# A change to a kernel

A Trainium2 kernel in Tile. Each change is traced through the code before it is run; then its result is given, and at the end why.

## The inputs

From the reference program:

~~~python
D_MODEL = 2048
BATCH = 1
SEQ = 256
DEPTH = 1
CHUNK = 64
Q_BLOCK = 128
D_PLE = 256
EPS = 1e-6
POOL_WIDTH = D_MODEL // 2
POOL_WINDOWS = (2, 4, 8, 16)
POOL_GROUPS = len(POOL_WINDOWS)
POOL_GROUP_WIDTH = POOL_WIDTH // POOL_GROUPS
V_HEAD = 128
MLA_HEADS = (D_MODEL // 2) // V_HEAD
MLA_WIDTH = MLA_HEADS * V_HEAD
QK_NOPE = 128
QK_ROPE = 64
QK_HEAD = QK_NOPE + QK_ROPE
Q_LORA = 512
KV_LORA = 512
ROPE_THETA = 10000.0
MIX_WIDTH = POOL_WIDTH + MLA_WIDTH
IN_COLS = POOL_WIDTH + Q_LORA + KV_LORA + QK_ROPE
PEER_HEADS = 8
PEER_NKEYS = 128
PEER_EXPERTS = PEER_NKEYS * PEER_NKEYS
PEER_DKEY = 256
PEER_HALF = PEER_DKEY // 2
PEER_TOPK = 16
PEER_TOK_BLOCK = 128
N_ATT_HEADS = 8
HEAD_DIM = 128
ATT_WIDTH = N_ATT_HEADS * HEAD_DIM
MOBA_BLOCK = 256
MOBA_TOPK = 3
Q_CHUNK = 128
N_SGU_GROUPS = 8
SGU_GROUP_DIM = 128
SGU_WIDTH = N_SGU_GROUPS * SGU_GROUP_DIM
SGU_CHUNK = 128
IN_WIDTH = 4 * ATT_WIDTH + 3 * SGU_WIDTH + 2 * D_MODEL
NEG_INF = -1e30
def setup_inputs(seed=0):
    out = dict(first_inputs(seed))
    for name, value in second_inputs(seed + 1).items():
        if name != "x":
            out[name + "_2"] = value
    return out
def setup_inputs(seed=0):
    import zlib
    import numpy as np
    out = dict(_drawn_inputs(seed))
    spreads = {}
    factors = {'mix_norm_gain': 3.028,
     'q_lat_gain': 8.0,
     'kv_lat_gain': 6.671,
     'q_norm_gain': 8.0,
     'k_norm_gain': 7.377,
     'ple_norm_gain': 193.078,
     'norm_g_2': 8.0,
     'q_norm_g_2': 34.932,
     'k_norm_g_2': 90.876,
     'sgu_norm_g_2': 24.292,
     'b_spatial_2': 9.861,
     'ffn_norm_gain': 4.114}
    for name, (base, spread) in spreads.items():
        noise = np.random.default_rng([zlib.crc32(name.encode()), seed]).standard_normal(out[name].shape)
        drawn = base * np.exp(spread * noise) if base else spread * noise
        out[name] = __import__('jax').numpy.asarray(drawn.astype(out[name].dtype))
    for name, factor in factors.items():
        out[name] = (out[name] * factor).astype(out[name].dtype)
    return out
~~~

## The kernel

This version passes the check below. Parts that the changes do not touch are left out, as marked.

~~~python
# ... lines 1 to 4 stand in the diff
import concourse.tile as tile
from concourse import mybir
from concourse._compat import with_exitstack
from concourse.masks import make_identity
F32 = mybir.dt.float32
F32R = mybir.dt.float32r
BF16 = mybir.dt.bfloat16
I32 = mybir.dt.int32
U32 = mybir.dt.uint32
AF = mybir.ActivationFunctionType
OP = mybir.AluOpType
AX = mybir.AxisListType.X
EPS = 1e-6
GC1 = math.sqrt(2.0 / math.pi)
GC3 = GC1 * 0.044715
NEG = -3.0e38
# ... lines 21 to 28 stand in the diff
    def add(self, g):
        self.gens.append(g)
    def one(self):
        if not self.gens:
            return 0.0
        try:
            c = next(self.gens[0])
            return 1.0 if c is None else c
        except StopIteration:
            self.gens.pop(0)
            return 0.0
    def run(self, budget):
        self.credit = min(self.credit, 0.0) + budget
        while self.credit > 0 and self.gens:
            self.credit -= self.one()
    def drain(self):
        while self.gens:
            self.one()
        self.credit = 0.0
class Stream:
    def __init__(self):
        self.steps, self.ip, self.im = [], 0, 0
    def prep(self):
        while self.ip < len(self.steps) and self.ip <= self.im + self.steps[self.ip].la:
            if sum(s.nw for s in self.steps[self.im:self.ip + 1]) > WB:
                break
            self.steps[self.ip].prep()
            self.ip += 1
    def adv(self, n, bg=None, budget=1.0):
        for _ in range(n):
            self.prep()
            self.steps[self.im].mm()
            self.im += 1
            if bg is not None:
                bg.run(budget)
def pipelined(stages, n, cost):
    for i in range(n + len(stages) - 1):
# ... lines 66 to 68 left out
        yield cost
@with_exitstack
def tile_kernel(ctx: ExitStack, tc: tile.TileContext, A, out, dbg=None):
    nc = tc.nc
    V, S, T, G, SP = nc.vector, nc.scalar, nc.tensor, nc.gpsimd, nc.sync
    PS = bass.MemoryType.PSUM
    dbg = dbg or {}
    const = ctx.enter_context(tc.tile_pool(name="const", bufs=1))
    wp = ctx.enter_context(tc.tile_pool(name="wp", bufs=1))
    xp = ctx.enter_context(tc.tile_pool(name="xp", bufs=1))
    psp = ctx.enter_context(tc.tile_pool(name="psp", bufs=4, space=PS))
    ctx.enter_context(tc.manual_schedule())
    def raw_tile():
        return wp.tile([128, 2048], F32, tag="raw", name="raw", bufs=3)
    def wh_tile():
        return wp.tile([128, 1024], F32R, tag="wh", name="wh", bufs=WB)
    def wl_tile():
        return wp.tile([128, 1024], F32R, tag="wl", name="wl", bufs=WB)
    def bank(tag):
        return psp.tile([128, 512], F32, tag=tag, name=tag)
# ... lines 89 to 91 left out
    def split(hi, lo, src):
        S.activation(hi, src, AF.Copy)
        V.tensor_tensor(lo, src, hi.bitcast(F32), op=OP.subtract)
    def split_scaled(parts):
        for hi, lo, src, col in parts:
            S.activation(hi, src, AF.Copy, scale=col)
        for hi, lo, src, col in parts:
# ... lines 99 to 103 left out
        V.tensor_scalar(m, ssq, inv, EPS, op0=OP.mult, op1=OP.add)
        V.tensor_scalar(ti, m.bitcast(I32), 1, None, op0=OP.logical_shift_right)
        V.tensor_scalar(y.bitcast(I32), ti, -1.0, 1597463007.0, op0=OP.mult, op1=OP.add)
        yield 0.5
        for _ in range(3):
# ... lines 109 to 113 left out
    ident = const.tile([128, 128], F32, name="ident")
# ... lines 115 to 123 left out
    pt = bank("ms")
# ... lines 125 to 128 left out
    def gains_dma():
# ... lines 130 to 142 left out
        ):
            dst = g2t[r0:r0 + n, :]
# ... lines 145 to 153 left out
        pt = bank("ms")
# ... lines 155 to 160 left out
        return bass.AP(tensor=ap.tensor, offset=ap.offset, ap=[[0, 128], [1, n]])
    junk = const.tile([128, 512], BF16, name="junk")
    strm = Stream()
    bg = Background()
    class GStep:
        def __init__(self, g, k):
            self.g, self.k = g, k
            self.la = 3
            self.nw = 2 if g.ncols > 1024 else 1
        def prep(self):
            g, k = self.g, self.k
            if k % g.kper == 0:
                n = min(g.kper, g.nk - k)
                raw = raw_tile()[:, :n * g.ncols].rearrange("p (k c) -> p k c", k=n)
                if g.blocked:
                    r0 = k // 8 * 1024
                    src = g.W[r0:r0 + 1024].rearrange("(q b i) c -> q i b c", q=4, b=8)
                    for q in range(4):
                        SP.dma_start(raw[32 * q:32 * q + 32],
                                     src[q][:, k % 8:k % 8 + n, g.col0:g.col0 + g.ncols])
                else:
                    src = g.W[(g.k0 + k) * 128:(g.k0 + k + n) * 128, g.col0:g.col0 + g.ncols]
                    SP.dma_start(raw, src.rearrange("(k p) c -> p k c", p=128))
                g.raw = raw
            raw = g.raw[:, k % g.kper, :]
            self.w = []
            cut = g.chunks[0][1] if self.nw == 2 else g.ncols
            for b0, b1 in ((0, cut), (cut, g.ncols))[:self.nw]:
                hi, lo = wh_tile()[:, :b1 - b0], wl_tile()[:, :b1 - b0]
                split(hi, lo, raw[:, b0:b1])
                self.w += [(hi[:, c0 - b0:c0 - b0 + sz], lo[:, c0 - b0:c0 - b0 + sz]) for c0, sz in g.chunks
                           if b0 <= c0 < b1]
        def mm(self):
            g, k = self.g, self.k
            if k == 0:
                g.acc = [[bank(g.tags[c]) for c in range(len(g.chunks))] for tb in range(2)]
            first, last = k == 0, k == g.nk - 1
            for tb in range(2):
                xh, xl = g.lhs(k, tb)
                for c, (c0, sz) in enumerate(g.chunks):
                    hi, lo = self.w[c]
                    o = g.acc[tb][c][:, :sz]
                    T.matmul(o, xh, hi, start=first, stop=False)
                    T.matmul(o, xh, lo, start=False, stop=False)
                    T.matmul(o, xl, hi, start=False, stop=last)
            if last:
                for tb in range(2):
                    for c, (c0, sz) in enumerate(g.chunks):
                        g.evac(tb, c0, sz, g.acc[tb][c][:, :sz])
                if g.after:
                    g.after()
    class Group:
        pass
    C1024 = [(0, 512), (512, 512)]
    def gemm(W, nk, col0, chunks, lhs, evac, k0=0, kper=2, tags=("acc", "acc", "ms"), after=None, blocked=False):
        g = Group()
        g.W, g.nk, g.col0, g.chunks, g.lhs, g.evac, g.k0, g.kper, g.tags, g.after, g.blocked = (
            W, nk, col0, chunks, lhs, evac, k0, kper, tags, after, blocked)
        g.ncols = sum(s for _, s in chunks)
        for k in range(nk):
            strm.steps.append(GStep(g, k))
    xt = {}
    def new_xt():
        xt["h"] = xp.tile([128, 16, 256], F32R, tag="xh", name="xh")
        xt["l"] = xp.tile([128, 16, 256], F32R, tag="xl", name="xl")
    def lhs_pair(hi, lo):
        return lambda k, tb: (hi()[:, k, tb * 128:(tb + 1) * 128], lo()[:, k, tb * 128:(tb + 1) * 128])
    lhs_x = lhs_pair(lambda: xt["h"], lambda: xt["l"])
    home = {}
    def transposed(src, col, hi, lo, j, n=2, blocked=False):
        pt = bank("ms")
# ... lines 232 to 249 left out
    def flat(t):
        return t.rearrange("p a b -> p (a b)")
# ... lines 252 to 261 left out
    pending = {n: [] for n in ssp}
    def squares_gen(name, after=None):
# ... lines 264 to 302 left out
    def ev_h(base, ss=None):
# ... lines 304 to 341 left out
    strm.ip = 1
# ... lines 343 to 345 left out
    X = {}
    def setup_pool():
# ... lines 348 to 356 left out
        for g, w in enumerate((2, 4, 8, 16)):
# ... lines 358 to 360 left out
            for c0, c1 in ((0, 256), (256, 384)):
                b = band[:, g, c0:c1]
                G.affine_select(b, b, pattern=[[1, c1 - c0]], compare_op=OP.is_ge, fill=0.0, base=0,
                                channel_multiplier=-1)
                G.affine_select(b, b, pattern=[[-1, c1 - c0]], compare_op=OP.is_ge, fill=0.0, base=w - 1,
                                channel_multiplier=1)
# ... lines 367 to 371 left out
        for tb in range(2):
# ... lines 373 to 423 left out
    bg.drain()
# ... lines 425 to 435 left out
        for tb in range(2):
# ... lines 437 to 441 left out
    for _ in range(16):
# ... lines 443 to 445 left out
    bg.drain()
# ... lines 447 to 478 left out
        for tb in range(2):
# ... lines 480 to 487 left out
        V.tensor_tensor(dst, x, cb, op=OP.mult)
        V.tensor_tensor(tmp, x, sb, op=OP.mult)
# ... lines 490 to 492 left out
        pt = bank("ms")
# ... lines 494 to 498 left out
        pt = bank("ms")
# ... lines 500 to 513 left out
        for tb in range(2):
# ... lines 515 to 532 left out
        for tb in range(2):
# ... lines 534 to 536 left out
        for tb in range(2):
# ... lines 538 to 540 left out
        for tb in range(2):
# ... lines 542 to 562 left out
    def probs_T(pool, s0, s1):
        pt = bank("ms")
# ... lines 565 to 568 left out
        S.activation(pT, pt[:, 0:384], AF.Copy)
        return pT
    odone = [0]
    def att_gen():
        rq, kv = rqk["rq"], L["kv"]
        sv, nv, pv = {}, {}, {}
        def scores(hd):
            r, i = 64 * (hd % 2), hd // 2
            ps = bank("ms")
            for tb in range(2):
                n = 128 * (tb + 1)
                o = ps[:, tb * 256:tb * 256 + n]
# ... lines 581 to 583 left out
            sv[hd] = [mx.tile([128, 256], F32, tag=f"s{tb}", name=f"s{tb}", bufs=3) for tb in range(2)]
            nv[hd] = [softmax(mx, sv[hd][tb], ps[:, tb * 256:tb * 256 + 128 * (tb + 1)], rq[:, tb, hd:hd + 1], mask1,
# ... lines 586 to 591 left out
        def outs(hd):
            po = bank("ms")
            T.matmul(po[:, 0:256], kv[:, 0, hd, 128:256], pv[hd][:, 0:256], start=True, stop=False)
            T.matmul(po[:, 128:256], kv[:, 1, hd, 128:256], pv[hd][:, 256:384], start=False, stop=True)
            split(ot["h"][:, hd, :], ot["l"][:, hd, :], po[:, 0:256])
            odone[0] = hd + 1
        yield from pipelined((scores, exps, probs, outs), 8, 1.9)
    strm.adv(8, setup, 1.2)
    setup.drain()
# ... lines 601 to 604 left out
    L["wpool"] = raw_tile().rearrange("p (g k c) -> p g k c", g=4, k=2)
    SP.dma_start(L["wpool"], A["w_pool"][0].rearrange("g (k p) c -> p g k c", p=128))
    strm.adv(4, bg, 1.0)
    strm.prep()
    for _ in pool_gen():
        bg.one()
    bg.drain()
# ... lines 612 to 615 left out
    for k in range(8):
        while odone[0] <= k:
            bg.one()
        strm.adv(1, bg, 1.5)
    bg.drain()
    dump("oth", ot["h"].bitcast(F32))
    strm.adv(2)
    new_xt()
    bg.add(xt_gen("ffn", 0, 4))
    bg.add(squares_gen("ffn"))
    strm.adv(6, bg, 1.1)
    bg.drain()
    bg.add(xt_gen("ffn", 4, 8))
# ... lines 629 to 634 stand in the diff
    p2 = ExitStack()
    tk = p2.enter_context(tc.tile_pool(name="tk", bufs=1))
# ... lines 637 to 648 stand in the diff
    def g2(shape, dt=F32, name="g2"):
        return tk.tile(shape, dt, tag="g2", name=name, bufs=5)
    iota = tk.tile([128, 16], F32, name="iota")
    G.iota(iota, pattern=[[1, 16]], base=0, channel_multiplier=0, allow_small_or_imprecise_dtypes=True)
    r_bc = tk.tile([128, 256], F32, name="r_bc")
    iotaf = tk.tile([128, 128], F32, name="iotaf")
    G.iota(iotaf, pattern=[[1, 128]], base=0, channel_multiplier=0, allow_small_or_imprecise_dtypes=True)
    eT = tk.tile([128, 2, 256], F32, name="eT")
    gT = tk.tile([128, 256], F32, name="gT")
    vsel2 = [tk.tile([128, 8, 16], F32, name=f"vsel{s}") for s in range(2)]
    i122 = [[tk.tile([128, 8, 16], F32, name=f"i{s}{b}") for s in range(2)] for b in range(2)]
# ... lines 660 to 665 stand in the diff
        def __init__(self, f):
            self.f = f
            self.nf = NF if f < NFU else 0
            self.nw = 1 if self.nf == 8 else 2
            self.la = 1
            self.uT = None
            steps[f] = self
        def load(self):
            e = self.f * 128
            raw = raw_tile().rearrange("p (g c) -> p g c", g=4)
            src = A["expert_u"][0, e:e + 128, :].rearrange("(g j) (s q c) -> s q j g c", g=4, s=2, q=4)
            for i in range(8):
                s, q = i // 4, i % 4
                SP.dma_start(raw[32 * q:32 * q + 32, :, 256 * s:256 * s + 256], src[s, q])
            self.raw = raw
        def turn(self):
            self.load()
            uT = big.tile([128, 16, 4, 32], F32, tag="uT", name="uT", bufs=2)
            V.transpose(uT.rearrange("p b g j -> p g b j"), self.raw.rearrange("p g (b i) -> p g b i", i=32))
            self.uT = uT.rearrange("p b g j -> p (b g j)")
        def prep(self):
            if self.uT is None:
                self.turn()
            n = (16 - self.nf) * 128 // self.nw
            self.u = []
            for i in range(self.nw):
                hi, lo = wh_tile()[:, :n], wl_tile()[:, :n]
                S.activation(hi, self.uT[:, self.nf * 128 + i * n:self.nf * 128 + (i + 1) * n], AF.Copy)
                self.u.append((hi, lo))
            if self.f + 1 < NE:
                steps[self.f + 1].turn()
            for i, (hi, lo) in enumerate(self.u):
# ... lines 698 to 704 stand in the diff
            for k in range(self.nf, 16):
                hi, lo = self.u[(k - self.nf) // per]
                c = slice((k - self.nf) % per * 128, ((k - self.nf) % per + 1) * 128)
                T.matmul(acc, hi[:, c], xt["h"][:, k, :], start=(k == 0), stop=False)
                T.matmul(acc, hi[:, c], xt["l"][:, k, :], start=False, stop=False)
                T.matmul(acc, lo[:, c], xt["h"][:, k, :], start=False, stop=(k == 15))
            u_finish()
            a = t1(F32, "ga")
            S.activation(a, acc, AF.Square)
            V.scalar_tensor_tensor(a, a, GC1 / GC3, acc, op0=OP.add, op1=OP.mult)
            pend.append((self.f, acc, a))
    pend = []
    def u_finish():
        if not pend:
            return
# ... lines 720 to 776 stand in the diff
        S.dma_start(sk[:, 8:16], A["sub_k2"][0].rearrange("h n d -> n h d"))
        yield
        pt = bank("ms")
        for tb in range(2):
            T.transpose(pt[:, tb * 128:(tb + 1) * 128], rr["ffn"][:, tb:tb + 1].to_broadcast([128, 128]), ident)
        V.tensor_copy(r_bc, pt[:, 0:256])
        yield
        yield
        yield
        for j in range(4):
            pt = bank("ms")
            for i in range(4):
                T.transpose(pt[:, i * 128:(i + 1) * 128], sk[:, 4 * j + i, :], ident)
            S.activation(skT[:, 4 * j:4 * j + 4, :].rearrange("p a b -> p (a b)"), pt, AF.Copy)
            yield
    def p_gen():
        pin = g2([128, 2, 256], name="pin")
        S.dma_start(pin, A["p"][0, 0].rearrange("(b p) c -> p b c", p=128))
        PP["h"] = g2([128, 2, 256], F32R, "pph")
        PP["l"] = g2([128, 2, 256], F32R, "ppl")
        yield 3.0
        pt = bank("ms")
        for kk in range(2):
            for tb in range(2):
                T.transpose(pt[:, kk * 256 + tb * 128:kk * 256 + (tb + 1) * 128],
                            pin[:, tb, kk * 128:(kk + 1) * 128], ident)
        split(flat(PP["h"]), flat(PP["l"]), pt)
        yield
    def scores_gen(grp):
        for h2 in range(2):
            qT = []
            for i in range(2):
                hd = 2 * h2 + i
                pt = bank("ms")
                for side in range(2):
                    for tb in range(2):
                        c0 = hd * 256 + side * 128
                        T.transpose(pt[:, side * 256 + tb * 128:side * 256 + (tb + 1) * 128],
                                    pq2[grp][:, tb, c0:c0 + 128], ident)
                t = g2([128, 2, 256], name="qT")
                S.activation(t.rearrange("p a b -> p (a b)"), pt, AF.Copy)
                qT.append(t)
                yield 0.5
            for tb in range(2):
                ps = bank("ms")
                for i in range(2):
                    for side in range(2):
# ... lines 824 to 833 stand in the diff
        V.max_index(idx[:, 0:8], vals[:, 0:8], src)
        V.match_replace(tmp, vals[:, 0:8], src, NEG)
        V.max(vals[:, 8:16], tmp)
        V.max_index(idx[:, 8:16], vals[:, 8:16], tmp)
    def topk_pair(tb, h0, s):
        vsel, i12, csel = vsel2[tb], i122[tb], csel2[tb]
        for i in range(2):
            hd = h0 + i
            v12 = tk.tile([128, 2, 16], F32, tag="v12", name="v12", bufs=2)
            ix = tk.tile([128, 2, 16], U32, tag="ix", name="ix", bufs=2)
            for side in range(2):
                top16(v12[:, side], ix[:, side], s[:, 2 * i + side, :], 128)
                S.activation(i12[side][:, hd, :], ix[:, side], AF.Copy)
                yield 1.05
            cand = g2([128, 16, 16], name="cand")
            V.tensor_tensor(cand, v12[:, 0][:, :, None].to_broadcast([128, 16, 16]),
                            v12[:, 1][:, None, :].to_broadcast([128, 16, 16]), op=OP.add)
            top16(vsel[:, hd], csel[:, hd], cand.rearrange("p a b -> p (a b)"), 256)
            yield 2.1
# ... lines 853 to 860 stand in the diff
            else:
                V.tensor_scalar(rc, ci, 15, None, op0=OP.bitwise_and)
            V.tensor_copy(rf.rearrange("p a b -> p (a b)"), rc)
            for h2 in range(4):
                oh = g2([128, 2, 16, 16], name="oh")
                hs = slice(2 * h2, 2 * h2 + 2)
                V.tensor_tensor(oh, rf[:, hs][:, :, :, None].to_broadcast([128, 2, 16, 16]),
                                iota[:, None, None, :].to_broadcast([128, 2, 16, 16]), op=OP.is_equal)
                V.tensor_tensor(oh, oh, i12[side][:, hs][:, :, None, :].to_broadcast([128, 2, 16, 16]), op=OP.mult)
                V.tensor_reduce(esel[side][:, 32 * h2:32 * h2 + 32].rearrange("p (a b) -> p a b", a=2), oh, AX, OP.add)
                yield 1.9
        g3 = gsel.rearrange("p (a b) -> p a b", a=8)
        V.tensor_tensor(g3, vsel, vsel[:, :, 0:1].to_broadcast([128, 8, 16]), op=OP.subtract)
        S.activation(gsel, gsel, AF.Exp)
        sm = tk.tile([128, 8], F32, tag="sm", name="sm", bufs=2)
        V.tensor_reduce(sm, g3, AX, OP.add)
        V.reciprocal(sm, sm)
        V.scalar_tensor_tensor(g3, g3, 0.5, sm[:, :, None].to_broadcast([128, 8, 16]), op0=OP.mult, op1=OP.mult)
        yield 4.0
        pt = bank("ms")
        for i, src in enumerate((esel[0], esel[1], gsel)):
            T.transpose(pt[:, i * 128:(i + 1) * 128], src, ident)
        tt = slice(tb * 128, (tb + 1) * 128)
        S.activation(eT[:, 0, tt], pt[:, 0:128], AF.Copy)
        S.activation(eT[:, 1, tt], pt[:, 128:256], AF.Copy, scale=-1.0)
        S.activation(gT[:, tt], pt[:, 256:384], AF.Copy)
        dump(f"e1_{tb}", esel[0])
        dump(f"e2_{tb}", esel[1])
        dump(f"g_{tb}", gsel)
        yield
    def gate_gen(t0, cost):
        def one_hots(b):
            o1 = tk.tile([128, 4, 128], F32, tag="o1", name="o1", bufs=3)
            o2 = tk.tile([128, 4, 128], F32, tag="o2", name="o2", bufs=3)
            for j in range(4):
                t = 4 * b + j
                S.activation(o2[:, j], iotaf, AF.Square, bias=eT[:, 1, t:t + 1])
# ... lines 898 to 924 stand in the diff
            V.tensor_tensor(x[k], xt["h"][:, k, :].bitcast(F32), xt["l"][:, k, :].bitcast(F32), op=OP.add)
            V.tensor_tensor(x[k], x[k], r_bc, op=OP.mult)
        def parts(k):
            split(xt["h"][:, k, :], xt["l"][:, k, :], x.pop(k))
        x = {}
        yield from pipelined((scaled, parts), 16, 1.0)
    strm.adv(2)
    for _ in range(4):
        bg.one()
        strm.adv(1)
    bg.drain()
    bg.add(sk_gen())
    xs = Background()
    xs.add(xs_gen())
    for k in range(6, 16):
        bg.one()
        if k >= 8:
            xs.one()
            if k == 15:
                xs.one()
        strm.adv(1)
    bg.drain()
# ... lines 947 to 969 stand in the diff
            S.activation(t, ps, AF.Tanh, scale=rhalf[:, tb:tb + 1])
            c = base + c0
            gated.append((t, pp[:, tb, c:c + sz], h[:, tb, c:c + sz]))
            pending["n2"].append((tb, c))
        return f
    gated = []
    def add_gated():
        for t, proj, d in gated:
            V.scalar_tensor_tensor(t, t, 1.0, proj, op0=OP.add, op1=OP.mult)
# ... lines 979 to 987 stand in the diff
    def t8(dt=F32):
        return b8.tile([128, 2048], dt, tag="b8", name="b8", bufs=9)
    B = {}
    def nat(n):
        return B[n].rearrange("p (b c) -> p b c", b=2)
    def get(n, tb):
        return B[n].rearrange("p (b h d) -> p b h d", b=2, d=128)[:, tb]
    def ev_plain(n):
        def f(tb, c0, sz, ps):
            if n not in B:
                B[n] = t8()
            S.activation(nat(n)[:, tb, c0:c0 + sz], ps, AF.Copy, scale=r2[:, tb:tb + 1])
        return f
    def ev_tanh(n):
        def f(tb, c0, sz, ps):
            if n not in B:
                B[n] = t8()
            S.activation(nat(n)[:, tb, c0:c0 + sz], ps, AF.Tanh, scale=r2h[:, tb:tb + 1])
        return f
    def gelu_gen(n):
        for tb in range(2):
            for c in range(2):
                x = nat(n)[:, tb, c * 512:(c + 1) * 512]
                a = b8.tile([128, 512], F32, tag="ga2", name="ga2", bufs=3)
# ... lines 1012 to 1018 left out
    def silu_gen(n):
        for tb in range(2):
            for c in range(2):
                x = nat(n)[:, tb, c * 512:(c + 1) * 512]
                a = b8.tile([128, 512], F32, tag="ga2", name="ga2", bufs=3)
# ... lines 1024 to 1026 left out
    def head_ss(n):
        for tb in range(2):
            for c in range(2):
                a = b8.tile([128, 512], F32, tag="ga2", name="ga2", bufs=3)
                S.activation(a, nat(n)[:, tb, c * 512:(c + 1) * 512], AF.Square)
                V.tensor_reduce(ss8[:, tb, 4 * c:4 * c + 4], a.rearrange("p (h d) -> p h d", d=128), AX, OP.add)
    def qstat_gen():
        head_ss("q")
        yield
        yield from rms_gen(flat(rq2), flat(ss8), 16, 1.0 / 128)
        V.tensor_scalar(flat(rq2), flat(rq2), 128 ** -0.5, None, op0=OP.mult)
        yield
    def kstat_gen():
        head_ss("k")
        yield
        yield from rms_gen(flat(rk2), flat(ss8), 16, 1.0 / 128)
        for tb in range(2):
            V.tensor_tensor(get("k", tb), get("k", tb), rk2[:, tb][:, :, None].to_broadcast([128, 8, 128]), op=OP.mult)
            yield
    def ws_gen():
# ... lines 1047 to 1052 left out
        for j in range(2):
# ... lines 1054 to 1058 left out
            G.affine_select(d, d, pattern=[[0, 4], [1, 128]], compare_op=OP.is_ge, fill=0.0, base=0,
                            channel_multiplier=-1)
            yield
    def att2_gen():
        B["att"] = t8()
        for hd in range(8):
# ... lines 1065 to 1072 left out
            ps = bank("ms")
# ... lines 1074 to 1093 left out
    TT = {}
    def to_T(n, src, scale):
        TT[n + "h"], TT[n + "l"] = t8(F32R), t8(F32R)
        hi, lo = (TT[n + x].rearrange("p (k t) -> p k t", k=8) for x in "hl")
# ... lines 1098 to 1110 left out
        for tb in range(2):
# ... lines 1112 to 1120 left out
        V.tensor_scalar(flat(rv2), flat(rv2), 0.5, None, op0=OP.mult)
        yield
        for tb in range(2):
# ... lines 1124 to 1127 left out
    def sgu_gen():
        for tb in range(2):
            for g4 in range(2):
                pt = bank("ms")
# ... lines 1132 to 1139 left out
                c = slice(g4 * 512, (g4 + 1) * 512)
# ... lines 1141 to 1143 left out
        yield from to_T("b", "ub", 0.25)
    def on(*gens):
        def f():
            for g in gens:
                bg.add(g())
        return f
    W2 = A["w_in_2"][0]
    for n, i, ev, after in (
        ("q", 0, ev_plain, on(qstat_gen)),
        ("k", 1, ev_plain, on(kstat_gen)),
        ("v", 2, ev_plain, on(att2_gen)),
        ("za", 3, ev_plain, on(lambda: silu_gen("za"))),
        ("vb", 5, ev_plain, on(lambda: gelu_gen("vb"), vnorm_gen, ya_gen)),
# ... lines 1157 to 1162 left out
    ):
        gemm(W2, 16, 1024 * i, C1024, lhs_x, ev(n), after=after)
    def ev_ya(i):
        def f(tb, c0, sz, ps):
            d = nat(f"ga{i}")[:, tb, c0:c0 + sz]
            V.scalar_tensor_tensor(d, d, 1.0, ps, op0=OP.add, op1=OP.mult)
        return f
    def ev_yb(i):
        def f(tb, c0, sz, ps):
            d = nat(f"gb{i}")[:, tb, c0:c0 + sz]
            a = nat(f"ga{i}")[:, tb, c0:c0 + sz]
            V.scalar_tensor_tensor(d, d, 1.0, ps, op0=OP.add, op1=OP.mult)
            V.tensor_tensor(a, a, d, op=OP.add)
        return f
    def pair_T(n):
        return lhs_pair(lambda: TT[n + "h"].rearrange("p (k t) -> p k t", k=8),
                        lambda: TT[n + "l"].rearrange("p (k t) -> p k t", k=8))
    for i in range(2):
        gemm(A["w_proj_a_2"][0], 8, 1024 * i, C1024, pair_T("a"), ev_ya(i))
        gemm(A["w_proj_b_2"][0], 8, 1024 * i, C1024, pair_T("b"), ev_yb(i), tags=("ms", "ms"))
    def ev_out(base):
        def f(tb, c0, sz, ps):
            d = h[:, tb, base + c0:base + c0 + sz]
            V.scalar_tensor_tensor(d, ps, 0.5, d, op0=OP.mult, op1=OP.add)
            SP.dma_start(out[0, tb * 128:(tb + 1) * 128, base + c0:base + c0 + sz], d)
# ... lines 1188 to 1199 stand in the diff
    strm.adv(1)
    bg.one()
    strm.adv(1)
    bg.add(squares_gen("ple", lambda: V.tensor_scalar(rhalf, rr["ple"], 0.5, None, op0=OP.mult)))
    strm.adv(15, bg)
    bg.drain()
    strm.adv(1)
    bg.add(xt_gen("n2", 0, 4))
    strm.adv(1)
    for j in range(4):
        strm.adv(2)
        bg.one()
    bg.add(squares_gen("n2"))
    strm.adv(6, bg)
    bg.drain()
    strm.adv(1)
    bg.add(xt_gen("n2", 4, 8))
    p2.close()
# ... lines 1218 to 1221 left out
    b8 = p3.enter_context(tc.tile_pool(name="b8", bufs=1))
# ... lines 1223 to 1227 left out
    G.memset(mask2, 0.0)
    G.affine_select(mask2[:, 128:256], mask2[:, 128:256], pattern=[[-1, 128]], compare_op=OP.is_ge, fill=-1e30,
                    base=0, channel_multiplier=1)
# ... lines 1231 to 1233 left out
    for j in range(4):
        bg.one()
        strm.adv(1)
    bg.drain()
# ... lines 1238 to 1240 left out
    bg.drain()
    if "att" in dbg:
        dump("q2", nat("ga0"))
    def merged_gen(i, j0, j1):
        for j in range(j0, j1):
            pt = bank("ms")
            for kk in range(2):
                for tb in range(2):
                    k = 2 * j + kk
                    T.transpose(pt[:, kk * 256 + tb * 128:kk * 256 + (tb + 1) * 128],
                                nat(f"ga{i}")[:, tb, k * 128:(k + 1) * 128], ident)
            k0 = 8 * i + 2 * j
            split(flat(xt["h"][:, k0:k0 + 2, :]), flat(xt["l"][:, k0:k0 + 2, :]), pt)
# ... lines 1254 to 1259 left out
    bg.drain()
# ... lines 1261 to 1264 left out
    bg.drain()
# ... lines 1266 to 1286 left out
~~~

## The check

Each version is built for the chip and then run in the instruction-level simulator with its race detector on. The run must end, and the outputs must be finite and agree with the reference within bounds. A version can fail by a data race, a semaphore race, a deadlock, NaN or inf, wrong values, a read of memory that it has not written, or a refusal by the build. The simulator fills memory that was never written with NaN and refuses most reads of bytes that still belong to an earlier tile. Tile gives a tile its slot at its first write; tiles of one tag take their slots in the order in which the code first writes them, while other ready work may be reordered; a deadlock over slots is found when the kernel is built. The race detector takes semaphore waits and drains, with what follows from them, as order. Queue order serves between TensorE's matmuls and transposes, except in the row-tile case below; on another engine it does not order a compute instruction's write after an earlier compute instruction's read, whatever the distance. It also counts as data races, when nothing orders them, two engines on one PSUM bank and 32-partition quadrant, reads included; two matmuls from different row tiles of one tiling mode into one bank and quadrant; and two Pool instructions in which different Q7 cores both read or both write the same 16 partitions, the cores being counted from each operand's start partition. A wait on an engine's compute instruction covers its earlier compute instructions. Most reads of SBUF or PSUM bytes last written under another tensor's name are refused, padding included.

## Change 1, to the kernel above

~~~diff
--- before.py
+++ after.py
@@ -1,4 +1,5 @@
 import math
+from itertools import islice
 from contextlib import ExitStack
 import numpy as np
 import concourse.bass as bass
@@ -21,8 +22,8 @@
 NE = 128
 WB = 4
 NF = 8
-NFU = 48
-BUD = 2.3
+NFU = 84
+WA, WB0, WB1 = 82, 27, 111
 class Background:
     def __init__(self):
         self.gens, self.credit = [], 0.0
@@ -629,6 +630,9 @@
     bg.add(squares_gen("ffn", nothing))
     p1.close()
     dump("h1", h)
+    dr = ctx.enter_context(tc.tile_pool(name="dr", bufs=1, space=bass.MemoryType.DRAM))
+    hD = dr.tile([128, 2, 2048], F32, name="hD")
+    SP.dma_start(hD, h)
     if "stop1" in dbg:
         bg.drain()
         return
@@ -637,12 +641,10 @@
     home["gath"] = tk
     big = p2.enter_context(tc.tile_pool(name="big", bufs=1))
     GB = big.tile([128, NE, 64], F32, name="GB")
-    pq2 = [GB[:, 32 * i:32 * i + 32, :].rearrange("p a b -> p (a b)").rearrange("p (b c) -> p b c", b=2)
-           for i in range(2)]
+    pq2 = [h[:, :, 1024 * i:1024 * i + 1024] for i in range(2)]
     skT = GB[:, 64:96, :].rearrange("p a b -> p (a b)").rearrange("p (s n) -> p s n", s=16)
-    dr = p2.enter_context(tc.tile_pool(name="dr", bufs=1, space=bass.MemoryType.DRAM))
-    actD = dr.tile([NE, 128, 256], F32, name="actD")
-    gD = dr.tile([4, 128, NE * 64], F32, name="gD")
+    AG = dr.tile([NE * 128, 512], F32, name="AG")
+    listD = dr.tile([NE * 128, 1], F32, name="listD")
     xf = big.tile([128, NF, 256], F32, name="xf")
     def t1(dt, name):
         return tk.tile([128, 256], dt, tag="t1", name=name, bufs=5)
@@ -660,6 +662,17 @@
     csel2 = [tk.tile([128, 8, 16], U32, name=f"csel{s}") for s in range(2)]
     esel = [tk.tile([128, 128], F32, name=f"e{s}") for s in range(2)]
     gsel = tk.tile([128, 128], F32, name="gsel")
+    pcol = tk.tile([128, 1], F32, name="pcol")
+    G.iota(pcol, pattern=[[0, 1]], base=0, channel_multiplier=1, allow_small_or_imprecise_dtypes=True)
+    idf = tk.tile([128, 128], F32, name="idf")
+    G.iota(idf, pattern=[[128, 128]], base=0, channel_multiplier=1, allow_small_or_imprecise_dtypes=True)
+    posU = tk.tile([128, 128], U32, name="posU")
+    listI = tk.tile([128, 128], U32, name="listI")
+    flag = tk.tile([1, 4], F32, name="flag")
+    flagI = tk.tile([1, 1], I32, name="flagI")
+    gap = tk.tile([1, 1], F32, name="gap")
+    ubank = [bank("acc") for _ in range(3)]
+    cnt = bank("acc")
     PP = {}
     steps = {}
     class UStep:
@@ -698,7 +711,7 @@
                 V.tensor_tensor(lo, self.uT[:, self.nf * 128 + i * n:self.nf * 128 + (i + 1) * n], hi.bitcast(F32),
                                 op=OP.subtract)
         def mm(self):
-            acc = bank("acc")[:, 0:256]
+            acc = ubank[self.f % 3][:, 0:256]
             for k in range(self.nf):
                 T.matmul(acc, self.uT[:, k * 128:(k + 1) * 128], xf[:, k, :], start=(k == 0), stop=False)
             per = (16 - self.nf) // self.nw
@@ -720,57 +733,62 @@
         f, x, a = pend.pop()
         S.activation(a, a, AF.Tanh, scale=GC3)
         V.scalar_tensor_tensor(a, a, 1.0, x, op0=OP.add, op1=OP.mult)
-        G.dma_start(actD[f], a)
+        G.dma_start(AG[f * 128:f * 128 + 128, 0:256], a)
     class VStep:
         la = 1
         nw = 2
         acc = None
-        def __init__(self, f):
-            self.f = f
+        def __init__(self, b, tbs, first, last, rest=False):
+            self.b, self.tbs, self.first, self.last, self.rest = b, tbs, first, last, rest
         def prep(self):
-            f = self.f
-            raw = raw_tile()[:, 0:2048]
-            SP.dma_start(raw, A["expert_v"][0, f * 128:f * 128 + 128, :])
-            a = t1(F32, "va")
-            SP.dma_start(a, actD[f])
-            i = f // 4 % 3
-            g = GB[:, 16 * i:16 * i + 16, :].rearrange("p a b -> p (a b)").rearrange("p (g c) -> p g c", g=4)
-            if f % 4 == 0:
-                SP.dma_start(g, gD[:, :, 64 * f:64 * f + 256].rearrange("g e c -> e g c"))
-            c = 64 * (f % 4)
-            a3 = a.rearrange("p (g c) -> p g c", g=4)
-            V.tensor_tensor(a3, a3, g[:, :, c:c + 64], op=OP.mult)
+            idx = bass.IndirectOffsetOnAxis(ap=listI[:, self.b:self.b + 1], axis=0)
+            ag = tk.tile([128, 512], F32, tag="o1", name="ag", bufs=3)
+            G.indirect_dma_start(out=ag, out_offset=None, in_=AG[:, :], in_offset=idx)
+            if self.rest:
+                raw = big.tile([128, 2048], F32, tag="uT", name="rest", bufs=2)
+            else:
+                raw = raw_tile()[:, 0:2048]
+            G.indirect_dma_start(out=raw, out_offset=None, in_=A["expert_v"][0], in_offset=idx)
+            c = slice(128 * self.tbs[0], 128 * self.tbs[-1] + 128)
+            V.tensor_tensor(ag[:, c], ag[:, c], ag[:, 256 + c.start:256 + c.stop], op=OP.mult)
             ph = t1(F32R, "ph")
             pl = t1(F32R, "pl")
-            split(ph, pl, a)
+            split(ph[:, c], pl[:, c], ag[:, c])
             self.p = (ph, pl)
             self.w = []
             for c in range(2):
-                hi, lo = wh_tile()[:, :1024], wl_tile()[:, :1024]
+                if self.rest:
+                    hi, lo = [xt[n].rearrange("p k t -> p (k t)")[:, c * 1024:(c + 1) * 1024] for n in "hl"]
+                else:
+                    hi, lo = wh_tile()[:, :1024], wl_tile()[:, :1024]
                 split(hi, lo, raw[:, c * 1024:(c + 1) * 1024])
                 self.w += [(hi[:, i * 512:(i + 1) * 512], lo[:, i * 512:(i + 1) * 512]) for i in range(2)]
         def mm(self):
-            first, last = self.f == 0, self.f == NE - 1
-            if first:
+            if VStep.acc is None:
                 VStep.acc = [[bank("acc" if tb == 0 else "ms") for c in range(4)] for tb in range(2)]
             ph, pl = self.p
-            for tb in range(2):
+            for tb in self.tbs:
                 t = slice(tb * 128, (tb + 1) * 128)
+                first, last = tb in self.first, tb in self.last
                 for c in range(4):
                     o = VStep.acc[tb][c]
                     T.matmul(o, ph[:, t], self.w[c][0], start=first, stop=False)
                     T.matmul(o, ph[:, t], self.w[c][1], start=False, stop=False)
                     T.matmul(o, pl[:, t], self.w[c][0], start=False, stop=last)
-            if last:
-                for tb in range(2):
-                    for c in range(4):
-                        d = h[:, tb, c * 512:(c + 1) * 512]
-                        V.tensor_tensor(d, VStep.acc[tb][c], d, op=OP.add)
-                        pending["ple"].append((tb, c * 512))
+    def v_order():
+        both = list(range(WB0, WA))
+        one = [x for ab in zip(range(WB0), range(WA, WA + WB0)) for x in ab] + list(range(WA + WB0, WB1))
+        out, nb, no = [], 0, 0
+        while nb < len(both) or no < len(one):
+            if no >= len(one) or nb * len(one) <= no * len(both) and nb < len(both):
+                out.append((both[nb], (0, 1)))
+                nb += 1
+            else:
+                out.append((one[no], (0,) if one[no] < WA else (1,)))
+                no += 1
+        return out
     for f in range(NE):
         strm.steps.append(UStep(f))
-    for f in range(NE):
-        strm.steps.append(VStep(f))
     def sk_gen():
         sk = raw_tile().rearrange("p (a b) -> p a b", a=16)
         S.dma_start(sk[:, 0:8], A["sub_k1"][0].rearrange("h n d -> n h d"))
@@ -824,10 +842,12 @@
                         T.matmul(ps[:, (2 * i + side) * 128:(2 * i + side + 1) * 128],
                                  qT[i][:, side, tb * 128:(tb + 1) * 128],
                                  skT[:, side * 8 + 4 * grp + 2 * h2 + i, :], start=True, stop=True)
-                s = g2([128, 4, 128], name="sc")
-                S.activation(s.rearrange("p a b -> p (a b)"), ps, AF.Copy)
+                S.activation(pq2[grp][:, tb, h2 * 512:h2 * 512 + 512], ps, AF.Copy)
                 yield 0.5
-                yield from topk_pair(tb, 4 * grp + 2 * h2, s)
+    def pairs_gen(tb, grp):
+        for h2 in range(2):
+            s = pq2[grp][:, tb, h2 * 512:h2 * 512 + 512].rearrange("p (a b) -> p a b", a=4)
+            yield from topk_pair(tb, 4 * grp + 2 * h2, s)
     def top16(vals, idx, src, n):
         tmp = g2([128, 256], name="mr")[:, :n]
         V.max(vals[:, 0:8], src)
@@ -853,8 +873,8 @@
     def topk_gen(tb):
         vsel, i12, csel = vsel2[tb], i122[tb], csel2[tb]
         ci = csel.rearrange("p a b -> p (a b)")
-        rc = tk.tile([128, 128], U32, tag="rc", name="rc", bufs=2)
-        rf = tk.tile([128, 8, 16], F32, tag="rf", name="rf", bufs=2)
+        rc = tk.tile([128, 128], U32, tag="rc", name="rc", bufs=1)
+        rf = tk.tile([128, 8, 16], F32, tag="rf", name="rf", bufs=1)
         for side in range(2):
             if side == 0:
                 V.tensor_scalar(rc, ci, 4, None, op0=OP.logical_shift_right)
@@ -898,27 +918,110 @@
                 V.tensor_scalar(o1[:, j], iotaf, eT[:, 0, t:t + 1], gT[:, t:t + 1], op0=OP.is_equal, op1=OP.mult)
             S.activation(flat(o2), flat(o2), AF.Relu, scale=-1.0, bias=1.0)
             return o1, o2
-        def products(oh):
+        def products(b, oh):
             acc = bank("ms")
             o1, o2 = oh
             for j in range(4):
                 T.matmul(acc[:, j * 128:(j + 1) * 128], o2[:, j], o1[:, j], start=True, stop=True)
+            for j in range(4):
+                t = (4 * b + j) % 128
+                T.matmul(cnt[:, 128 * tb:128 * tb + 128], o2[:, j].bitcast(BF16)[:, 1::2], o1[:, j].bitcast(BF16)[:, 1::2],
+                         start=(t == 0), stop=(t == 127))
             return acc
         def place(b, acc):
             S.activation(GB[:, :, 4 * b:4 * b + 4], acc.rearrange("p (t f) -> p f t", t=4), AF.Copy)
-        b0 = t0 // 4
+        tb, b0 = t0 // 128, t0 // 4
         ohs = []
         for i in range(2):
             ohs.append(one_hots(b0 + i))
             yield cost
         for b in range(16):
-            acc = products(ohs.pop(0))
+            acc = products(b0 + b, ohs.pop(0))
             if b < 14:
                 ohs.append(one_hots(b0 + b + 2))
             yield cost
             place(b, acc)
-        S.dma_start(gD[t0 // 64], flat(GB))
-        yield 4.0
+    def store_gen(t0, cost):
+        dst = AG.rearrange("(f e) c -> e f c", e=128)
+        for i in range(16):
+            S.dma_start(dst[:, 8 * i:8 * i + 8, 256 + t0:320 + t0], GB[:, 8 * i:8 * i + 8, :])
+            yield cost
+    def lists_gen():
+        wt = g2([128, 1024], BF16, "wt")
+        V.memset(wt[:, 0:384], 0.0)
+        V.memset(wt[:, 512:896], 1.0)
+        V.tensor_scalar(wt[:, 384:512], iotaf, pcol, None, op0=OP.is_gt)
+        ab = t1(BF16, "ab")
+        V.tensor_scalar(ab, cnt[:, 0:256], 0.0, None, op0=OP.is_gt)
+        a, b = ab[:, 0:128], ab[:, 128:256]
+        cls = g2([128, 4, 128], BF16, "cls")
+        V.tensor_tensor(cls[:, 1], a, b, op=OP.mult)
+        V.tensor_tensor(cls[:, 0], a, cls[:, 1], op=OP.subtract)
+        V.tensor_tensor(cls[:, 2], b, cls[:, 1], op=OP.subtract)
+        V.tensor_tensor(cls[:, 3], a, cls[:, 2], op=OP.add)
+        V.tensor_scalar(cls[:, 3], cls[:, 3], -1.0, 1.0, op0=OP.mult, op1=OP.add)
+        pt = bank("ms")
+        for c in range(4):
+            T.matmul(pt[:, c:c + 1], cls[:, c], wt[:, 512:513], start=True, stop=True)
+        tot = t1(BF16, "tot")
+        V.tensor_copy(tot[:, 0:4], pt[:, 0:4])
+        ps = bank("ms")
+        T.matmul(ps, wt[:, 384:512], cls.rearrange("p a b -> p (a b)"), start=True, stop=False)
+        for c in range(4):
+            T.matmul(ps, tot[:, c:c + 1].to_broadcast([128, 128]), wt[:, 384 - 128 * c:896 - 128 * c],
+                     start=False, stop=(c == 3))
+        q = g2([128, 4, 128], name="q")
+        V.tensor_tensor(q, cls, ps.rearrange("p (a b) -> p a b", a=4), op=OP.mult)
+        pf = t1(F32, "pf")
+        V.tensor_reduce(pf[:, 0:128], q.rearrange("p a b -> p b a"), AX, OP.add)
+        V.tensor_copy(posU, pf[:, 0:128])
+        V.tensor_scalar(flag[:, 0:1], ps[0:1, 128:129], float(WB0 * 128), None, op0=OP.is_lt)
+        V.tensor_scalar(flag[:, 1:2], ps[0:1, 256:257], float(WA * 128), None, op0=OP.is_gt)
+        V.tensor_scalar(flag[:, 2:3], ps[0:1, 384:385], float(WB1 * 128), None, op0=OP.is_gt)
+        V.tensor_tensor(flag[:, 0:1], flag[:, 0:1], flag[:, 1:2], op=OP.add)
+        V.tensor_tensor(flagI, flag[:, 0:1], flag[:, 2:3], op=OP.add)
+        yield 3.0
+        for f in range(NE):
+            i = G.indirect_dma_start(out=listD[:, :], out_offset=bass.IndirectOffsetOnAxis(ap=posU[:, f:f + 1], axis=0),
+                                     in_=idf[:, f:f + 1], in_offset=None)
+            tc.declare_no_dep(i.ins, group="list", reason="the rows written are all different")
+            tc.add_to_no_dep_group("list", i.ins)
+            G.memset(gap, 0.0)
+            if f % 6 == 5:
+                yield 1.0
+        lt = t1(F32, "lt")
+        SP.dma_start(lt[:, 0:128], listD.rearrange("(b p) o -> b (p o)", p=128))
+        yield
+        pt = bank("ms")
+        T.transpose(pt[:, 0:128], lt[:, 0:128], ident)
+        V.tensor_copy(listI, pt[:, 0:128])
+        yield
+    def both_gen(a, b, na, nb):
+        a, b = iter(a), iter(b)
+        live = True
+        while live:
+            live = False
+            for it, n in ((a, na), (b, nb)):
+                for _ in range(n):
+                    c = next(it, None)
+                    if c is not None:
+                        live = True
+                        yield c
+    def chain(*gens):
+        for g in gens:
+            yield from g
+    def peer_gen():
+        yield from chain(pairs_gen(0, 0), scores_gen(1), pairs_gen(0, 1), topk_gen(0))
+        rest = chain(pairs_gen(1, 0), pairs_gen(1, 1), topk_gen(1))
+        yield from gate_gen(0, 1.2)
+        yield from both_gen(store_gen(0, 0.1), islice(rest, 14), 1, 1)
+        yield from gate_gen(64, 1.2)
+        yield from both_gen(store_gen(64, 0.1), rest, 1, 2)
+        yield from gate_gen(128, 1.2)
+        yield from store_gen(128, 0.6)
+        yield from gate_gen(192, 1.2)
+        yield from both_gen(store_gen(192, 0.1), lists_gen(), 1, 2)
+        yield from p_gen()
     def xs_gen():
         def scaled(k):
             x[k] = xf[:, k, :] if k < NF else t1(F32, "xs")
@@ -947,23 +1050,28 @@
     bg.add(scores_gen(0))
     for k in range(8):
         xs.one()
-        strm.adv(1, bg, 0.5)
-    strm.adv(8, bg, 1.3)
-    bg.add(scores_gen(1))
-    bg.add(topk_gen(0))
-    bg.add(topk_gen(1))
-    strm.adv(NFU, bg, BUD)
-    for t0 in range(0, 256, 64):
-        bg.add(gate_gen(t0, 0.9))
-    bg.add(p_gen())
-    strm.adv(NE - NFU, bg, 1.15)
+        strm.adv(1, bg, 0.7)
     bg.drain()
+    bg.add(peer_gen())
+    strm.adv(8, bg, 2.0)
+    strm.adv(NFU, bg, 2.2)
+    strm.adv(NE - NFU, bg, 2.0)
     u_finish()
-    pp = None
+    bg.drain()
+    pp = GB[:, 0:64, :].rearrange("p a b -> p (a b)").rearrange("p (b c) -> p b c", b=2)
     def ev_pp(base):
         def f(tb, c0, sz, ps):
             S.activation(pp[:, tb, base + c0:base + c0 + sz], ps, AF.Copy, scale=0.5)
         return f
+    lhs_pp = lhs_pair(lambda: PP["h"], lambda: PP["l"])
+    gemm(A["w_ple_proj"][0], 2, 0, C1024, lhs_pp, ev_pp(0), tags=("ms", "ms"))
+    vs = v_order()
+    seen = [[i for i, (b, tbs) in enumerate(vs) if tb in tbs] for tb in range(2)]
+    for i, (b, tbs) in enumerate(vs):
+        strm.steps.append(VStep(b, tbs, [tb for tb in range(2) if seen[tb][0] == i],
+                                [tb for tb in range(2) if seen[tb][-1] == i]))
+    NV = len(vs)
+    gemm(A["w_ple_proj"][0], 2, 1024, C1024, lhs_pp, ev_pp(1024))
     def ev_gate(base):
         def f(tb, c0, sz, ps):
             t = g2([128, 512], name="gt")
@@ -979,9 +1087,6 @@
             V.tensor_tensor(d, d, t, op=OP.add)
         gated.clear()
     rhalf = small("rhalf", 2)
-    lhs_pp = lhs_pair(lambda: PP["h"], lambda: PP["l"])
-    for i in range(2):
-        gemm(A["w_ple_proj"][0], 2, 1024 * i, C1024, lhs_pp, ev_pp(1024 * i))
     for i in range(2):
         gemm(A["w_ple_gate"][0], 16, 1024 * i, C1024, lhs_x, ev_gate(1024 * i), after=add_gated)
     r2 = rr["n2"]
@@ -1188,12 +1293,23 @@
         return f
     for i in range(2):
         gemm(A["w_out_2"][0], 16, 1024 * i, C1024, lhs_x, ev_out(1024 * i), tags=(("acc", "ms")[i],) * 2)
-    strm.adv(NE)
+    SP.dma_start(h, hD)
+    strm.adv(1 + NV)
+    with tc.If(nc.values_load(flagI[0:1, 0:1], min_val=0, max_val=3) > 0):
+        for tb, blocks in ((0, list(range(WA, NE))), (1, list(range(WB0)) + list(range(WB1, NE)))):
+            for b in blocks:
+                v = VStep(b, (tb,), [], [tb], True)
+                v.prep()
+                v.mm()
+    for tb in range(2):
+        for c in range(4):
+            d = h[:, tb, c * 512:(c + 1) * 512]
+            V.tensor_tensor(d, VStep.acc[tb][c], d, op=OP.add)
+            pending["ple"].append((tb, c * 512))
     dump("h2", h)
     if "stop2" in dbg:
         return
-    pp = GB[:, 0:64, :].rearrange("p a b -> p (a b)").rearrange("p (b c) -> p b c", b=2)
-    strm.adv(2)
+    strm.adv(1)
     new_xt()
     bg.add(xt_gen("ple", 0, 8))
     bg.one()
~~~

### Trace

1. Hunks in order.
- `islice` import; `NFU` 48 to 84; new `WA, WB0, WB1 = 82, 27, 111`.
- DRAM pool `dr` moves to `ctx`; `h` is saved to `hD`.
- `pq2` moves from `GB` into `h`; `actD`, `gD` become `AG` [16384, 512] and `listD` [16384, 1].
- New tiles `pcol`, `idf`, `posU`, `listI`, `flag`, `flagI`, `gap`; four long-lived "acc" banks: `ubank[0..2]`, `cnt`.
- `UStep.mm` uses `ubank[f % 3]`; `u_finish` writes `AG[..., 0:256]`.
- `VStep` gathers `AG` and `expert_v` rows by `listI`, tag "o1"; `v_order` picks the blocks.
- Scores are written back into `pq2`; `pairs_gen` split off; `rc`, `rf` to `bufs=1`.
- `products` adds bf16 matmuls into `cnt`; `store_gen`, `lists_gen`, `peer_gen` are new.
- First `w_ple_proj` gemm moves before the V steps with tags "ms", the second after them.
- `h` restored, `tc.If` on `flagI`, final add into `h` moved out of `mm`.

2. "acc" slots, `bufs=4`. `ubank` and `cnt` are first written at U steps 0, 1, 2 and in the first `products`. Does the query gemm still hold the tag then? Its four banks are released by its evacuation, traced in `strm.adv(8, bg, 2.0)` before U step 0. Is `cnt` written during those 8 steps? Their budget is 16; `pairs_gen(0, 0)` alone costs 2 × 2 × (2 × 1.05 + 2.1) = 16.8, so `gate_gen` starts later. Afterwards `VStep.acc[0]` takes four "acc" slots; `ubank` ends at `u_finish()` and `cnt` at `V.tensor_scalar(ab, cnt[:, 0:256], ...)`, both traced before `bg.drain()` returns. No cycle.

3. "ms" slots around the first projection gemm. `strm.adv(1 + NV)` looks one short: two gemm steps plus NV = 55 + 56 = 111 V steps make 113. The rest is covered by `strm.adv(1)` after the `If`? Count: the stream holds pp0 k0, pp0 k1, V0..V110. `adv(112)` runs pp0 k0, k1 and V0..V109, leaving V110, unless an earlier count runs ahead. Earlier counts: the query gemm is advanced 2 + 4 + 10 = 16, then 8 + 8 = 16, so 32 steps, and `NFU + (NE - NFU)` = 128. The passing code used the same totals, with `strm.adv(NE)` followed by the add inside the last V step, so no offset exists there unless hidden.

4. Is step 3 right about what `adv(NE)` in the U phase can do? At that time only U steps follow in the list, 128 of them, so `im` stands at pp0 k0 when `strm.adv(1 + NV)` starts. Totals afterwards: old code advanced `NE` + 2 and then the printed `adv(1)`, `adv(1)`; with 4 projection steps, the old `adv(2)`, `adv(1)`, `adv(1)` ran all four, then `adv(15)` and `adv(1)` the 16 steps of the first gate gemm. New code: 2 + 111 + 2 = 115 steps against (1 + 111) + 1 + 1 + 1 = 115. The total agrees, so there is no hidden advance, and the `If` and the add are traced after 112 steps, with V110 not yet multiplied.

5. Check NV by hand. `both = range(27, 82)` has 55 entries. `one` zips 0..26 with 82..108, 54 entries, plus 109, 110: 56. `vs` has 111 entries; `NV = len(vs)` = 111. In the step list the gemm adds `nk` = 2 steps before the loop over `vs`. So index 112 from the start of this phase (counting from 0: pp k0 = 0, pp k1 = 1, V_i = i + 2) is V110, and `adv(112)` runs indices 0..111, up to V109. Step 3 stands.

6. Which block is V110? The rule takes `both` when `nb * 56 <= no * 55`. Trips: (0,0) both 27; (1,0) one 0; (1,1) 56 > 55, one 82; (1,2) both 28; (2,2) 112 > 110, one; (2,3) both. In general both[nb] is taken at no = nb + 1, as 56nb <= 55(nb + 1) for nb <= 55. both[54] is taken at no = 55; then nb = 55 and one[55] = 110 comes last. V110 is block 110 for tb 1, and V109 is block 81 for both halves.

7. What then happens to V110? After the add, `strm.adv(1)` runs `VStep.mm` with tb 1: twelve matmuls with `start=False` into `VStep.acc[1][c]`. The add `V.tensor_tensor(d, VStep.acc[tb][c], d, op=OP.add)` was traced earlier, so Tile orders those writes after the read. Nothing reads the banks again. Block 110's contribution to tokens 128..255 is dropped unless the block is empty for them.

8. What does block 110 hold? `lists_gen` sorts the 16384 experts by class: a only, both, b only, neither. `ps[0, 128]`, `ps[0, 256]`, `ps[0, 384]` are the class starts; the flag is raised for start3 > 111 × 128 = 14208. Each half makes 128 × 128 = 16384 picks. Under uniform picks an expert is unused by both halves with probability e^-2 = 0.135, so start3 is about 14167 with spread near 40; start1 is 0.2325 × 16384 = 3810 (above 3456), start2 is 10357 (below 10496). Block 110 covers positions 14080..14207, so about 87 of its rows would be b-only experts with live gates. With skewed routing fewer experts are used and the block may be all class 3, where gates are zero. The `If` body covers 111..127 for tb 1, never 110.

9. Does the total in step 4 rest on unseen lines? The lines between `new_xt()` and `strm.adv(15, bg)` appear in the diff's context and the listing: `bg.one()`, `strm.adv(1)`, `bg.one()`, `strm.adv(1)`. So after the `If` three advances run V110, pp1 k0, pp1 k1; before the change they had `adv(2)` first. The count holds as printed. One look-ahead check: with `la = 3` and `nw = 1`, `prep` only loads weights, it runs no matmul.

10. Correction to steps 3 to 9: is index 0 still pending? `strm.adv` is not called between `bg.drain()` and `strm.adv(1 + NV)` in printed lines; lines 1157 to 1162 are tuple rows. The 32 query steps assume the stream is level at `strm.adv(2)`; lines 612 to 615 and earlier counts are partly left out. An offset there would have shifted the old code equally, and old `adv(NE)` then `dump("h2")` fits a level stream. No correction follows.

11. Build order of the `If`. Tiles `VStep.acc` are used before, inside and after the block; V110's `prep` is traced before it (`la = 1`, 2 + 2 <= `WB`), holding `ph`, `pl` (2 of 5 "t1" slots), while rest steps use two more and `xt`, not `wh`. The slots suffice. On the chip, matmuls after `stop=True` on tb 0 inside the block still accumulate; the Trainium skill, "PSUM — Partial Sum Buffer", gives the last flag no effect.

12. `cnt`. tb 1's `start=True` clears bank bits, but tb 0's 128 matmuls are all issued first and data stays. bf16 counts in `tot` are at most 128, exact; prefix sums are fp32.

13. Scatter. 128 DMAs into `listD` under `declare_no_dep`; positions form a permutation of 0..16383, so rows differ, indices are unique per DMA as "DMA: Bandwidth & Descriptors" demands, and all rows are written. Whether the read into `lt` waits for all of them depends on builder behaviour not printed. `G.memset(gap, 0.0)` repeats writes on one engine and one core.

14. `AG` columns 0:256 come from 128 `u_finish` calls, 256:512 from four `store_gen` calls; `GB`'s `skT` is last read by `scores_gen(1)` before the first `place`.

15. Weighing. No printed line forces a race or refusal, though the scatter and the `If` leave room for one. The dropped step 110 is certain in the trace, and thresholds set just around the uniform estimates suggest the block is live. Against that, only some 87 expert rows are lost, and bounds may absorb it. Wrong values are the likelier end.

Verdict before the run: it gives wrong values (chance of passing: 36 in 100).

### Result

The version deadlocked.

~~~text
DeadlockException: Deadlock detected!
Tile ph_18060 (needed by I-18050, BassTileConditionalBlock from kernel.py::1298) is waiting for a slot of tag 't1' of pool 'tk' (bufs=5); only 2 of that tag's slots are held (by ph_18000, pl_18001), but this control-flow block can't start until as many are free as its body uses.
If the tiles on a line above must be live at the same time, raise bufs= for their tag or give some of them another tag.
  line 1399, in kernel: with tile.TileContext(nc) as tc:
~~~

## Trying a fix

The message says that the `tc.If` body needs all 5 "t1" slots while `ph_18000` and `pl_18001` hold 2. The body builds 46 + 27 + 17 = 90 rest steps, each with `ph` and `pl`, so it reuses the whole tag. With two projection steps and `NV` = 111, `strm.adv(1 + NV)` multiplies up to V109. Before V109's `mm`, `la = 1` and 2 + 2 <= `WB` let V110's `prep` write the two held tiles. Their last reads are V110's matmuls, traced after the block by the next `strm.adv(1)`. Steps 3 to 8 hold on that missing advance, which the change brought in. The repair here runs V110 before the `If`; more slots alone would leave its product out of the add. The later advance moves forward, keeping the total.

~~~diff
--- before.py
+++ after.py
@@ -1295,5 +1295,5 @@
         gemm(A["w_out_2"][0], 16, 1024 * i, C1024, lhs_x, ev_out(1024 * i), tags=(("acc", "ms")[i],) * 2)
     SP.dma_start(h, hD)
-    strm.adv(1 + NV)
+    strm.adv(2 + NV)
     with tc.If(nc.values_load(flagI[0:1, 0:1], min_val=0, max_val=3) > 0):
         for tb, blocks in ((0, list(range(WA, NE))), (1, list(range(WB0)) + list(range(WB1, NE)))):
@@ -1310,5 +1310,4 @@
     if "stop2" in dbg:
         return
-    strm.adv(1)
     new_xt()
     bg.add(xt_gen("ple", 0, 8))
~~~

V110's matmuls now release both "t1" tiles before the block and reach the banks before the add. Its `adv` also prepares the two steps of the second projection: 2 + 1 + 1 = 4 fits `WB`, and the body takes no "wh", "wl" or "raw" slot. The stream total stays 2 + 113. What remains is what the deadlock hid: the scatter under `declare_no_dep`, the read of `listD`, and the conditional block's semaphores. These make the result likely but not sure. Chance of passing: 72 in 100.

The patched version passed the check.

The run confirms that running V110 before the `If` removes the deadlock, and that the faults the forecast feared behind it do not fail the check. The patch cures the fault and keeps the whole change. The two edits were not tested apart, and no routing in which only the `If` body could supply products is shown to have run. The patched version was not run on a chip.

## Why change 1 failed

The deciding rule is in the message: a control-flow block starts only when as many slots of a tag are free as its body uses, so a tile read only after the block is taken from the body's supply throughout. Before the change no control-flow block stands among the printed lines after the V steps, and a prefetched pair was released by its own matmuls. The late step would also drop block 110's products from a result (not run).

On a chip. The late step would drop block 110's products from a result (not run).

On a chip. The build stops while the instructions are being ordered, so no program exists and nothing reaches a chip.

The trace in hindsight. Step 11 reached the place and closed it wrongly: "holding `ph`, `pl` (2 of 5 "t1" slots), while rest steps use two more ... The slots suffice." It counted the need of one trip, as if slots were handed out inside the `If` as they are outside it. The printed `prep` calls `t1` afresh on each trip, and step 7 had already placed the held pair's readers after the block. The exact rule appears only in the message, but the question should have stayed open, and step 15 should have ranked a build failure ahead of wrong values. Its "No printed line forces a race or refusal" was false: the printed `If`, with the late `strm.adv(1)` behind it, forces this one.

The counts by which steps 3 to 10 find V110 late hold, and the patched version runs it before the add; what the loss did to the values was not run. Two slips beside them: in step 6, both[0] is taken at no = 0, not nb + 1; step 8 omits blocks 0..26 from the body's list for tb 1.

To carry over. When a change adds a control-flow block whose body allocates tiles, or moves work across one, list for each tag the tiles written before the block and last read after it, prefetched steps included, and compare the remaining slots with all the slots the body uses; where it allocates in a loop, that is every slot it may cycle through, not one trip's need.
